# A change to a kernel

A Trainium2 kernel in raw Bass. Each change is traced through the code before it is run; then its result is given, and at the end why.

## The inputs

From the reference program:

~~~python
D_MODEL = 1024
BATCH = 1
SEQ = 512
DEPTH = 1
N_MEM = 256
EPS = 1e-6
GLA_HEADS = 4
GLA_DK = D_MODEL // (2 * GLA_HEADS)
GLA_DV = D_MODEL // GLA_HEADS
GLA_RANK = 16
GLA_GATE_NORM = 16.0
GLA_CHUNK = 64
DSA_HEADS = 8
DSA_KV_HEADS = 2
DSA_HD = D_MODEL // DSA_HEADS
IDX_HEADS = 8
IDX_DIM = 64
TOPK_MAX = 256
Q_BLOCK = 128
REL_BUCKETS = 32
REL_MAX_DIST = 128
X_HEADS = 4
X_HD = D_MODEL // X_HEADS
N_BRANCH = 3
SPLIT_SIZES = (
    GLA_HEADS * GLA_DK,
    GLA_HEADS * GLA_DK,
    GLA_HEADS * GLA_DV,
    GLA_RANK,
    GLA_HEADS * GLA_DV,
    DSA_HEADS * DSA_HD,
    DSA_KV_HEADS * DSA_HD,
    DSA_KV_HEADS * DSA_HD,
    IDX_HEADS * IDX_DIM,
    IDX_DIM,
    IDX_HEADS,
    DSA_HEADS * DSA_HD,
    X_HEADS * X_HD,
    X_HEADS * X_HD,
    N_BRANCH * D_MODEL,
)
W_IN_COLS = 11352
DEPTH_2 = 2
N_A_LAYERS = DEPTH_2 // 2
N_B_LAYERS = DEPTH_2 - N_A_LAYERS
HEAD_DIM = 64
ROPE_THETA = 10000.0
MLSTM_HEADS = 4
MLSTM_DQK = MLSTM_DV // 2
MLSTM_CHUNK = 64
def setup_inputs(seed=0):
    out = dict(first_inputs(seed))
    for name, value in second_inputs(seed + 1).items():
        if name != "x":
            out[name + "_2"] = value
    return out
def setup_inputs(seed=0):
    import zlib
    import numpy as np
    out = dict(_drawn_inputs(seed))
    spreads = {}
    factors = {'g_mem': 5.444,
     'g_mem_2': 3.64,
     'sinks_b_2': 27.334,
     'b_gla_a': 3.147,
     'g_gla': 2.872,
     'g_mlstm_out_2': 3.06,
     'g_kv_2': 8.0}
    for name, (base, spread) in spreads.items():
        noise = np.random.default_rng([zlib.crc32(name.encode()), seed]).standard_normal(out[name].shape)
        drawn = base * np.exp(spread * noise) if base else spread * noise
        out[name] = __import__('jax').numpy.asarray(drawn.astype(out[name].dtype))
    for name, factor in factors.items():
        out[name] = (out[name] * factor).astype(out[name].dtype)
    return out
~~~

## The kernel

This version passes the check below. Parts that the changes do not touch are left out, as marked.

~~~python
import math
from contextlib import ExitStack
import numpy as np
import concourse.bass as bass
from concourse import mybir
F32 = mybir.dt.float32
F32R = mybir.dt.float32r
I32 = mybir.dt.int32
U32 = mybir.dt.uint32
ALU = mybir.AluOpType
ACT = mybir.ActivationFunctionType
AX = mybir.AxisListType
P = 128
D = 1024
T = 512
NT = T // P
KT = D // P
C = 256
# ... lines 19 to 25 left out
X_H, X_HD = 4, 256
# ... lines 27 to 29 left out
MEM_H, MEM_HD = 4, 64
# ... lines 31 to 54 left out
        for half in range(2):
            order.append(6 * (block // 3) + 3 * half + block % 3)
    return order
SWA_ORDER = swa_columns()
# ... lines 59 to 117 left out
    def next(self, sem, by=1):
        self.at[sem.name] = self.at.get(sem.name, 0) + by
        self.eng.wait_ge(sem, self.at[sem.name])
    def link(self, instruction):
        self.links += 1
        instruction.then_inc(self.chain, 1)
        self.eng.wait_ge(self.chain, self.links)
def build(nc, stream, x_in, mem_in, mem2_in, consts, cols, gposts, wup, gmlb, pos_in, line, out):
    ctx = ExitStack()
    with ctx:
# ... lines 128 to 131 left out
            def place(tensor, at, shape, dt=F32):
                with ExitStack() as inner:
                    if at:
                        inner.enter_context(nc.sbuf_tensor(f"before_{tensor}", [P, int(at * 256)], F32))
                    return inner.enter_context(nc.sbuf_tensor(tensor, shape, dt))
# ... lines 137 to 145 left out
        small = sb("small", [P, 512])
        place, close = region("H", 32)
        hhi = place("hhi", 0, [P, KT, T], F32R)
        hlo = place("hlo", 16, [P, KT, T], F32R)
        o_ffn = place("o_ffn", 0, [P, NT, D])
        xn_ffn = place("xn_ffn", 16, [P, NT, D])
# ... lines 152 to 157 stand in the diff
        mo = place("mo", 28, [P, 2, T])
        close()
        place, close = region("XR", 16)
        X = place("X", 0, [P, NT, D])
# ... lines 162 to 169 left out
        place, close = region("R", 99)
# ... lines 171 to 240 left out
        rb = place("rb", 89, [P, NT, C])
        slg0 = place("slg0", 93, [P, 2, 2, C])
        memxb = place("memxb", 70, [P, 2, D])
        memjb = place("memjb", 62, [P, 2, D])
# ... lines 245 to 250 stand in the diff
        ahi = place("ahi", 0, [P, FFT, T], F32R)
        alo = place("alo", 44, [P, FFT, T], F32R)
# ... lines 253 to 259 stand in the diff
        u64 = K[:, K_U64:K_U64 + P]
        u128 = K[:, K_U128:K_U128 + P]
        ones = K[:, K_ONE:K_ONE + P]
        swa = K[:, K_SWA:K_SWA + C]
# ... lines 264 to 269 left out
        ss = small[:, 0:16]
        root = small[:, 16:32]
        rstd = small[:, 32:48]
        iwt = small[:, 48:80].rearrange("p (t h) -> p t h", t=NT)
        nmax = small[:, 80:88].rearrange("p (b t) -> p b t", b=2)
        psum_ = small[:, 340:348].rearrange("p (b t) -> p b t", b=2)
        prec = small[:, 360:368].rearrange("p (b t) -> p b t", b=2)
        top8 = small[:, 96:104]
        dec = small[:, 104:136].rearrange("p (h c) -> p h c", h=GLA_H)
        lgt = small[:, 136:168].rearrange("p (t g) -> p t g", t=NT)
        lex = small[:, 184:200].rearrange("p (t h) -> p t h", t=NT)
        lgf = small[:, 200:216].rearrange("p (t h) -> p t h", t=NT)
# ... lines 282 to 289 stand in the diff
        posi = small[:, 316:320].bitcast(I32)
        lden = small[:, 320:324]
        def seen(qt):
            return maskt[:, sum(MASK_COLS[:qt - 1]):sum(MASK_COLS[:qt])]
# ... lines 294 to 301 left out
        S = {}
# ... lines 303 to 310 left out
        for name in """x_loaded0 x_loaded1 x_loaded2 x_loaded3 vectors_loaded ident_loaded tables_loaded gate_w_loaded
# ... lines 312 to 316 left out
                score_masked lg_psum lg_ready p_exp p_norm p_turned pt_ready pv_psum o_copied o_sq o_sum o_root
# ... lines 318 to 325 left out
        def _(pe):
# ... lines 327 to 337 left out
            def gemm_features(hi, lo, groups=(0, P), tokens=T, arrival=None, between=None):
# ... lines 339 to 351 left out
            def gemm_tokens(hi, lo, width=C, tiles=NT, arrival=None, between=None):
                nonlocal n, m
                slot_begin()
                p = n % 2
                for t in range(tiles):
                    if between:
                        between(t)
                    out_ = PS[:, 2 * (m % 2) + t // 2, (t % 2) * C:(t % 2) * C + width]
                    for i, k in enumerate(row_order(m) if arrival is normed_twice else range(KT)):
                        if arrival and t == 0:
                            arrival(i)
                        last = three(out_, i, KT, (hi[:, k, t * P:t * P + P], lo[:, k, t * P:t * P + P]),
                                     (whi[:, p, k, 0:width], wlo[:, p, k, 0:width]))
                last.then_inc(slot_used[p], 1)
                n, m = n + 1, m + 1
# ... lines 367 to 407 left out
            def turn_normed(src, ready):
                stored()
                tiles = src.shape[1]
                for t in range(tiles):
                    w.next(ready)
                    for k in row_order(m):
                        last = nc.tensor.transpose(PS[:, k, t * P:t * P + P], src[:, t, k * P:k * P + P], ident)
# ... lines 415 to 423 left out
            def memory_pairs(q_, slot=None):
                def logits(u):
                    b = 0 if u else 4
                    for t in range(NT):
                        for i in range(2):
                            r = slice(MEM_HD * i, MEM_HD * i + MEM_HD)
                            last = nc.tensor.matmul(PS[:, b + 2 * i + t // 2, (t % 2) * C:(t % 2) * C + M],
                                                    q_[r, u, t * P:t * P + P], mk2[r, u, :], start=True, stop=True)
                            if t == NT - 1:
                                last.then_inc(S["lg_psum"], 1)
                def turn(h):
                    b = (0 if h // 2 else 4) + 2 * (h % 2)
                    w.next(S["p_norm"])
                    for j in range(2):
                        for t in range(NT):
                            last = nc.tensor.transpose(PS[:, b + j, t * P:t * P + P], xp2[:, h, t, j * P:j * P + P], ident)
# ... lines 440 to 449 left out
                logits(0)
# ... lines 451 to 453 left out
                logits(1)
                for h in range(3):
                    turn(h)
                values(0)
# ... lines 458 to 463 stand in the diff
                    pe.wait_ge(pair_free[query % 2], query // 2 + 1)
                    if h:
                        w.next(S["p_exp"])
                    for t in range(NT):
                        for i in range(2):
                            last = nc.tensor.matmul(PS[:, 4 + t // 2, (t % 2) * C:(t % 2) * C + M], xq[:, 2 * h + i, t * P:t * P + P],
                                                    mk[:, 2 * h + i, :], start=(i == 0), stop=(i == 1))
                    last.then_inc(S["lg_psum"], 1)
                def turn():
                    w.next(S["p_norm"])
                    if h:
                        w.next(S["o_copied"])
                    for j in range(2):
                        for t in range(NT):
                            last = nc.tensor.transpose(PS[:, 6 + j, t * P:t * P + P], xp[:, h % 2, t, j * P:j * P + P], ident)
# ... lines 479 to 486 left out
                return logits, turn, values
            def index_scores(qt, half):
                for h in range(4 * half, 4 * half + 4):
                    if qt > 1 or half:
# ... lines 491 to 494 left out
            def merge(beside=None, arrival=None, ahead=None):
                for c in range(4):
                    if c == 3 and ahead:
                        ahead()
                    gemm_features(hhi, hlo, between=beside if c == 0 else None)
# ... lines 500 to 504 left out
            gemm_features(hhi, hlo, groups=(0,), arrival=normed)
            gemm_features(hhi, hlo)
            pe.wait_ge(S["tables_loaded"], 16)
            pe.wait_ge(pair_free[0], 1)
            for t in range(NT):
                nc.tensor.transpose(PS[:, 4, t * 32:t * 32 + 32], spT[IDX_D:IDX_D + 32, t * P:t * P + P],
                                    ident[IDX_D:IDX_D + 32, IDX_D:IDX_D + 32])
            nc.tensor.matmul(PS[0:DSA_H, 5, 0:384], relb_v, hot, start=True, stop=True).then_inc(S["iw_turned"], 1)
            gemm_features(hhi, hlo)
# ... lines 514 to 615 left out
            def logits(u):
                pair_, qt = u // NT, u % NT
                if u:
                    w.next(S["lg_ready"])
                if qt == 0:
                    pe.wait_ge(pair_free[query_slot[pair_] % 2], query_slot[pair_] // 2 + 1)
                for i in range(2):
                    last = nc.tensor.matmul(PS[:, 4 + i, 0:(qt + 1) * P], dq[:, 2 * pair_ + i, qt * P:qt * P + P],
                                            dk[:, pair_ // 2, 0:(qt + 1) * P], start=True, stop=True)
                last.then_inc(S["lg_psum"], 1)
# ... lines 626 to 643 left out
            def units(first):
                def at(g, late):
# ... lines 646 to 648 left out
                    else:
                        turn(u)
                        if u + 1 < 4 * NT:
                            logits(u + 1)
                return at
            query_slot, value_slot = [m + 1, m + 3, m + 5, m + 7], m + 2
            gemm_features(hhi, hlo)
            gemm_features(hhi, hlo)
            gemm_tokens(hhi, hlo, between=lambda t: logits(0) if t == 2 else None)
            for c in range(7):
                gemm_features(hhi, hlo, between=units(2 * c))
# ... lines 660 to 662 left out
            def turn_memory():
                w.next(S["o_copied"])
                w.next(S["lg_ready"])
                w.next(S["p_exp"], 4 * NT)
                for t in range(2):
                    w.next(S["memn_ready"])
                    for k in range(KT):
                        last = nc.tensor.transpose(PS[:, 4 + k % 4, k // 4 * C + t * P:k // 4 * C + t * P + P],
                                                   memx[:, t, k * P:k * P + P], ident)
# ... lines 672 to 677 left out
            for c in range(4):
                gemm_tokens(cmhi, cmlo, tiles=2)
            heads = [cross_head(h, m + h) for h in range(X_H)]
            def cross_steps(c):
                def at(g, late):
                    q = 2 * g + late
                    if q == 1 and c < X_H:
# ... lines 685 to 687 left out
                    if q == 2 and c:
                        heads[c - 1][2]()
                return at
            gemm_features(hhi, hlo)
# ... lines 692 to 697 stand in the diff
            merge()
            def pair_split(i):
                if i % 2 == 0:
                    w.next(S["y_lo"])
            project(dhi, dlo, 4, pair_split)
            def feed_forward():
# ... lines 704 to 712 left out
                with pe.Fori(0, FFT // 2) as i:
                    for p, g, kk, mm in ((a, ga, ka, ma), (b, gb, kb, mb)):
                        pe.wait_ge(lo_ready[p], i + (kk + 1))
                        pe.wait_ge(pair_free[g], i + mm)
                        for j in range(2):
                            for at_, k in enumerate(order):
                                if p == a and j == 0 and at_ >= 2:
                                    pe.wait_ge(S["hlo_ready"], h0 + at_ - 1)
                                last = three(PS[:, 2 * g + j, :], at_, KT,
                                             (whi[:, p, k, j * P:j * P + P], wlo[:, p, k, j * P:j * P + P]),
                                             (hhi[:, k, :], hlo[:, k, :]))
# ... lines 724 to 748 left out
            for c in range(4):
# ... lines 750 to 755 left out
                elif c == 2:
                    w.next(S["logf_ready"])
                    nc.tensor.matmul(PS[:, 4, 0:16], u128, small[:, 200:216], start=True, stop=True).then_inc(S["cl_psum"], 1)
# ... lines 759 to 788 left out
            for k in range(6):
                if k >= 4:
                    w.next(S["y_lo"])
                for t in range(NT):
                    if k == 0:
                        w.next(S["hm_done"])
                    last = nc.tensor.transpose(PS[:, 4 + k % 4, t * P:t * P + P],
                                               hm[:, t].rearrange("p h d -> p (h d)")[:, k * P:k * P + P], ident)
# ... lines 797 to 803 left out
            gemm_tokens(hhi, hlo, arrival=normed_twice, between=lambda t: w.next(S["hlo_ready"]) if t == 2 else None)
# ... lines 805 to 808 left out
            def turn_rotated(src):
                b = other_pair()
                w.next(S["rope_done"])
                for j in range(2):
                    for t in range(NT):
                        last = nc.tensor.transpose(PS[:, b + j, t * P:t * P + P], src[:, t, j * P:j * P + P], ident)
                    last.then_inc(S["rope_turned"], 1)
            def turn_memory_half(first):
                b = other_pair()
                for t in range(2):
                    if first == 0:
                        w.next(S["memn_ready"])
                    for i in range(4):
                        last = nc.tensor.transpose(PS[:, b + i % 2, i // 2 * C + t * P:i // 2 * C + t * P + P],
                                                   memxb[:, t, (first + i) * P:(first + i) * P + P], ident)
                        if t:
                            last.then_inc(S["norm_turned"], 1)
            def logits(u):
                pair_, half = u // 2, u % 2
                if u:
                    w.next(S["lg_ready"])
                for t in (2 * half, 2 * half + 1):
                    k0, o0 = max(t - 1, 0) * P, 0 if t else P
                    for i in range(2):
                        r = slice(SW_HD * i, SW_HD * i + SW_HD)
                        last = nc.tensor.matmul(PS[:, 4 + i, (t % 2) * C + o0:(t % 2) * C + C], qrT[r, pair_, t * P:t * P + P],
                                                krT[r, pair_ // 3, k0:t * P + P], start=True, stop=True)
                last.then_inc(S["lg_psum"], 1)
            def turn(u):
                w.next(S["p_norm"])
                if u:
# ... lines 840 to 846 stand in the diff
                if u == 0:
                    pe.wait_ge(pair_free[value_slot % 2], value_slot // 2 + 1)
                for j, (t, b) in enumerate(swa_blocks(u % 2)):
                    for i in range(2):
                        h = SWA_ORDER[2 * (u // 2) + i]
# ... lines 852 to 864 left out
            def memory_turn(h):
                w.next(S["mp_norm"])
                for j in range(2):
                    for t in range(NT):
                        last = nc.tensor.transpose(PS[:, 2 * (h % 2) + j, t * P:t * P + P], xp2[:, h, t, j * P:j * P + P], ident)
# ... lines 870 to 878 left out
                last.then_inc(S["mpv_psum"], 1)
            gemm_tokens(bhi, blo, between=lambda t: turn_rotated(skr) if t == 3 else None)
            w.next(S["rot_copied"], 2)
# ... lines 882 to 898 stand in the diff
                    turn_rotated(skr)
            def beside_memory_queries(g, late):
                if late:
                    values(2 + g)
                    if g == 0:
# ... lines 904 to 923 stand in the diff
            w.next(S["rot_copied"], 2)
            gemm_features(bhi, blo, between=beside_memory_queries)
            w.next(S["hlo_ready"], 4)
            gemm_features(mhib, mlob, tokens=M, between=beside_memory_keys)
# ... lines 928 to 952 stand in the diff
            values(11)
            memory_turn(3)
            memory_values(1)
            w.next(S["lg_ready"])
# ... lines 957 to 962 left out
        def _(act):
            w = Waits(act, S["act_chain"])
            n = m = 0
            def copy(out_, in_, scale=1.0, func=ACT.Copy):
                return nc.scalar.activation(out_, in_, func, scale=scale)
# ... lines 968 to 986 left out
            def store_features(dst, c, scale=1.0, tokens=T):
                computed()
                taken(copy(dst[:, 2 * c:2 * c + 2, :], pair()[:, :, 0:tokens], scale))
            def store_tokens(dst, c, scale=1.0, tiles=NT, func=ACT.Copy):
                computed()
                taken(copy(dst[:, :, c * C:(c + 1) * C], pair_tokens()[:, 0:tiles, :], scale, func))
# ... lines 993 to 997 left out
            def row_root(src, junk, t, out_, signal):
                w.link(nc.scalar.activation(junk[:, t], src[:, t], ACT.Square, accum_out=ss[:, out_ + t:out_ + t + 1]))
                nc.scalar.activation(root[:, out_ + t:out_ + t + 1], ss[:, out_ + t:out_ + t + 1], ACT.Sqrt, bias=epsv,
                                     scale=1.0 / D).then_inc(S[signal], 1)
# ... lines 1002 to 1081 left out
            def row_exps(p, b, h):
                for t in range(NT):
                    last = nc.scalar.activation(p[:, t, :], PS[:, b + t // 2, (t % 2) * C:(t % 2) * C + C], ACT.Exp,
                                                bias=nmax[:, h % 2, t:t + 1], accum_out=psum_[:, h % 2, t:t + 1])
# ... lines 1086 to 1093 left out
            def cross_exps(h):
                w.next(S["lg_ready"])
                row_exps(xp[:, h % 2], 4, h).then_inc(S["p_exp"], 1)
# ... lines 1097 to 1102 left out
            def memory_pairs(dst, beside=None, slot=None):
                def bank(h):
                    return (0 if h // 2 else 4) + 2 * (h % 2)
                def exps(h):
                    w.next(S["lg_ready"])
                    row_exps(xp2[:, h], bank(h), h).then_inc(S["p_exp"], 1)
# ... lines 1109 to 1153 left out
            nc.scalar.activation(lscr[:, :, :], lscr[:, :, :], ACT.Ln, bias=1.0).then_inc(S["la_exp"], 1)
# ... lines 1155 to 1164 left out
            for h in range(GLA_H):
# ... lines 1166 to 1169 left out
                copy(ge[:, h % 2, 1, :], PS[:, 4 + h, :], -1.0 / GLA_NORM, ACT.Exp).then_inc(S["eb_ready"], 1)
# ... lines 1171 to 1206 left out
            def exps(u):
                w.next(S["lg_ready"])
                L = (u % NT + 1) * P
                for i in range(2):
                    last = nc.scalar.activation(lg[:, u % 2, i, 0:L], lg[:, u % 2, i, 0:L], ACT.Exp,
                                                bias=nmax[:, u % 2, i:i + 1], accum_out=psum_[:, u % 2, i:i + 1])
                last.then_inc(S["p_exp"], 1)
# ... lines 1214 to 1301 left out
            for c in range(4):
# ... lines 1303 to 1307 left out
                if c == 1:
# ... lines 1309 to 1313 left out
                    nc.scalar.activation(lex[:, :, :], lex[:, :, :], ACT.Ln, bias=1.0).then_inc(S["la_exp"], 1)
            w.next(S["lb_psum"])
            copy(Lb[:, :, :], PS[:, 4:8, :]).then_inc(S["lb_ready"], 1)
            for h in range(ML_H):
# ... lines 1318 to 1320 left out
                for s in range(NT):
                    for j in range(s, NT):
                        js = slice(j * P, j * P + P)
                        src, bias = (at[:, s, js], 0.0) if j == s else (Lb[:, h, js], bi[:, s, j, h:h + 1])
                        last = nc.scalar.activation(at[:, s, js], src, ACT.Exp, bias=bias)
# ... lines 1326 to 1331 left out
                for t in range(NT):
                    w.link(nc.scalar.activation(ljunk[:, :], hm[:, t, h, :], ACT.Square,
                                                accum_out=ss[:, 4 * t + h:4 * t + h + 1]))
            nc.scalar.activation(root[:, 0:16], ss[:, 0:16], ACT.Sqrt, bias=epsv, scale=1.0 / ML_DV).then_inc(S["hm_root"], 1)
# ... lines 1336 to 1344 left out
            for before, ks in ((0, row_order(m)[:1]), (1, row_order(m)[1:])):
                split_before = w.at[S["norm_turned"].name] + before
                upper(V_KV, hhi, ks)
# ... lines 1348 to 1359 left out
            def upper_half(first):
                b = 2 * ((m + 1) % 2)
                w.next(S["norm_turned"], 4)
                for i in range(4):
                    if i >= 2:
                        act.wait_ge(S["hlo_ready"], w.at[S["norm_turned"].name] - 4 + KT + i - 1)
                    k = first + i
                    copy(mhib[:, k, :], PS[:, b + i % 2, i // 2 * C:i // 2 * C + C], V[:, V_MEM1 + k:V_MEM1 + k + 1])\
# ... lines 1368 to 1380 stand in the diff
                w.next(S["p_turned"])
                blocks = len(swa_blocks(u % 2))
                copy(spt[:, :, 0:blocks, :], PS[:, 6:8, 0:blocks * P].rearrange("p i (b q) -> p i b q", q=P)).then_inc(S["pt_ready"], 1)
            def output(u):
                w.next(S["pv_psum"])
                q0 = 2 * P * (u % 2)
                for i in range(2):
                    h = SWA_ORDER[2 * (u // 2) + i]
                    r = slice(SW_HD * (h % 2), SW_HD * (h % 2) + SW_HD)
                    last = copy(so[r, h // 2, q0:q0 + 2 * P], PS[r, 6, 0:2 * P])
                last.then_inc(S["o_copied"], 1)
            def memory_exps(h):
                w.next(S["mlg_ready"])
                for t in range(NT):
                    last = nc.scalar.activation(xp2[:, h, t, :], PS[:, 2 * (h % 2) + t // 2, (t % 2) * C:(t % 2) * C + C], ACT.Exp,
                                                bias=nmaxm[:, h, t:t + 1], accum_out=psumm[:, h, t:t + 1])
                last.then_inc(S["mp_exp"], 1)
# ... lines 1398 to 1403 left out
            def output_pair(c, done):
                w.next(S["o_copied"], done)
                output_part(so, c, yhi[:, 2 * c:2 * c + 2, :])
# ... lines 1407 to 1412 left out
            exps(0)
            store_tokens(sv, 0)
            turned(0)
# ... lines 1416 to 1468 stand in the diff
            memory_turned(3)
            memory_output(1)
            w.next(S["mo_copied"], 2)
# ... lines 1472 to 1475 left out
        def _(dve):
# ... lines 1477 to 1487 left out
            def passed(count=1):
                nonlocal n, m
                for _ in range(count):
# ... lines 1491 to 1495 left out
            def norm_rows(t, src, dst, at_, roots, signal):
                w.next(roots)
                w.link(V_.reciprocal(rstd[:, at_ + t:at_ + t + 1], root[:, at_ + t:at_ + t + 1]))
                V_.tensor_scalar(dst[:, t], src[:, t], rstd[:, at_ + t:at_ + t + 1], None, ALU.mult).then_inc(signal, 1)
# ... lines 1500 to 1502 left out
            def lower(gain, hi, lo, ks=None):
                for k in ks or row_order(m):
                    w.next(S["hhi_ready"])
                    V_.scalar_tensor_tensor(lo[:, k, :], PS[:, k, 0:hi.shape[2]], V[:, gain + k:gain + k + 1],
                                            hi[:, k, :], ALU.mult, ALU.subtract).then_inc(S["hlo_ready"], 1)
            def take_output(o, c, banks, free):
                for half in (slice(0, 2), slice(2, 4)):
                    w.next(S["o_sq"], 2)
                    last = V_.tensor_tensor(o[:, half, c * C:(c + 1) * C], banks[:, half],
                                            gpost[:, c * C:(c + 1) * C].unsqueeze(1).broadcast_to([P, 2, C]), ALU.mult)
                last.then_inc(free, 1)
            def last_slot(o, normed, bank, more):
                nonlocal n
                w.link(V_.tensor_reduce(first_mean, part[:, :, 0:3], AX.X, ALU.add))
                V_.tensor_scalar(first_mean, first_mean, 1.0 / D, EPS, ALU.mult, ALU.add).then_inc(S["o_sum"], 1)
                for t in range(NT):
                    w.next(S["o_sq"])
                    V_.tensor_tensor(o[:, t, 3 * C:], PS[:, bank + t, 0:C], gpost[:, 3 * C:], ALU.mult).then_inc(S["last_free"], 1)
# ... lines 1521 to 1523 left out
                    V_.scalar_tensor_tensor(X[:, t], o[:, t], rstd[:, t:t + 1], X[:, t], ALU.mult, ALU.add).then_inc(S["x_new"], 1)
# ... lines 1525 to 1544 left out
            def output_lower(o, c):
                output_part(o, c, yhi[:, 2 * c:2 * c + 2, :], ylo[:, 2 * c:2 * c + 2, :])
            def z_products(o):
                for c in range(4):
                    oc = o[:, 2 * c:2 * c + 2, :]
                    dve.wait_ge(pair_free[m % 2], m // 2 + 1)
                    V_.tensor_tensor(oc, oc, ztmp[:, :, :], ALU.mult).then_inc(S["z_prod"], 1)
                    passed()
                    output_lower(o, c)
            def merge(branch, beside=None, ahead=None):
                nonlocal n, m
                for c in range(4):
# ... lines 1557 to 1564 left out
                    V_.tensor_tensor(gprod[:, :, :], pair(), gsig[:, :, :], ALU.mult).then_inc(pair_free[m % 2], 1)
                    dve.wait_ge(pair_free[m % 2], m // 2 + 1)
                    last = V_.tensor_tensor(mc, mc, gprod[:, :, :], ALU.add)
                    if branch == 2:
                        last.then_inc(S["merged_ready"], 1)
                    else:
                        w.link(last)
                    passed()
                    if branch == 2:
# ... lines 1574 to 1585 stand in the diff
                return V_.tensor_reduce(nmax[:, h % 2, :], PS[:, b:b + 2, :].rearrange("p b (u c) -> p (b u) c", u=2),
                                        AX.X, ALU.max, negate=True)
            def lower_memory():
                for k in range(KT):
                    w.next(S["hhi_ready"])
                    V_.scalar_tensor_tensor(cmlo[:, k, :], PS[:, 4 + k % 4, k // 4 * C:k // 4 * C + C], V[:, V_MEM + k:V_MEM + k + 1],
                                            cmhi[:, k, :], ALU.mult, ALU.subtract).then_inc(S["hlo_ready"], 1)
            def cross_softmax(h):
                w.next(S["lg_psum"])
                row_peaks(h, 4).then_inc(S["lg_ready"], 1)
                scale(h, xp[:, h % 2], NT)
            def memory_pairs(beside=None, slot=0):
                for u in range(2):
                    for h in (2 * u, 2 * u + 1):
                        w.next(S["lg_psum"])
                        row_peaks(h, (0 if u else 4) + 2 * (h % 2)).then_inc(S["lg_ready"], 1)
                    for h in (2 * u, 2 * u + 1):
                        scale(h, xp2[:, h], NT)
# ... lines 1604 to 1608 left out
                w.next(S["p_turned"], MEM_H)
            def index_sum(qt, half):
                score = seen(qt)
                for h in range(4 * half, 4 * half + 4):
                    w.next(S["relu_ready"])
                    r_, iw = relu[:, h % 4, 0:(qt + 1) * P], iwt[:, qt, h:h + 1]
                    if h == 0:
                        last = V_.tensor_scalar(score, r_, iw, None, ALU.mult)
                    else:
                        last = V_.scalar_tensor_tensor(score, r_, iw, score, ALU.mult, ALU.add)
                    last.then_inc(S["relu_used"], 1)
                    w.next(S["relu_used"])
            def take(qt, rounds, first=False, last=False):
# ... lines 1622 to 1626 left out
                if last:
                    w.link(V_.tensor_scalar(seen(qt), seen(qt), TAKEN, NEG, ALU.not_equal, ALU.mult))
# ... lines 1629 to 1631 left out
            lower(V_PRE, hhi, hlo)
# ... lines 1633 to 1635 left out
            V_.tensor_scalar(iwt, PS[:, 4, 0:128].rearrange("p (t c) -> p t c", t=NT)[:, :, 16:24],
                             IDX_H ** -0.5, IDX_D ** -0.5, ALU.mult, ALU.mult).then_inc(S["special_ready"], 1)
# ... lines 1638 to 1655 left out
            for h in range(GLA_H):
# ... lines 1657 to 1662 left out
                V_.tensor_tensor(gq[:, h, :], gq[:, h, :], up, ALU.mult).then_inc(S["gk_ready"], 1)
# ... lines 1664 to 1700 left out
            def z_gain(c):
                for v in range(2):
                    V_.scalar_tensor_tensor(go[:, 2 * c + v, :], go[:, 2 * c + v, :], V[:, V_GLA + v:V_GLA + v + 1],
                                            zbuf[:, 2 * c + v, :], ALU.mult, ALU.mult).then_inc(S["z_gain"], 1)
# ... lines 1705 to 1709 left out
            V_.reciprocal(rstd16, root[:, 0:16]).then_inc(S["gla_rstd"], 1)
# ... lines 1711 to 1715 left out
            for h in range(GLA_H):
                w.next(S["z_gain"], 2)
                gh = go[:, 2 * h:2 * h + 2, :]
                V_.tensor_tensor(gh, gh, PS[:, 4 + h, :].unsqueeze(1).broadcast_to([P, 2, T]), ALU.mult).then_inc(S["z_prod"], 1)
# ... lines 1720 to 1724 left out
            for c in range(4):
# ... lines 1726 to 1728 left out
                V_.tensor_tensor(merged[:, 2 * c:2 * c + 2, :], pair(), gsig4[:, c], ALU.mult).then_inc(pair_free[m % 2], 1)
# ... lines 1730 to 1733 left out
            def peaks(u):
                heads, qt = 2 * (u // NT), u % NT
                w.next(S["lg_psum"])
                L = (qt + 1) * P
                near = min(L, C)
                l_ = lg[:, u % 2, :, 0:L]
                mask = seen(qt) if qt else dcm
                w.link(V_.tensor_tensor(l_, PS[:, 4:6, 0:L], mask.unsqueeze(1).broadcast_to([P, 2, L]), ALU.add))
                w.link(V_.tensor_tensor(l_[:, :, L - near:L], l_[:, :, L - near:L], tbias[:, heads:heads + 2, C - near:C], ALU.add))
                V_.tensor_reduce(nmax[:, u % 2, 0:2], l_, AX.X, ALU.max, negate=True).then_inc(S["lg_ready"], 1)
            def spread(u):
                scale(u, lg[:, u % 2, :, 0:(u % NT + 1) * P], 2)
            def z_product(c):
# ... lines 1747 to 1749 left out
                V_.tensor_tensor(oc, oc, ztmp[:, :, :], ALU.mult).then_inc(S["z_prod"], 1)
# ... lines 1751 to 1778 left out
            def feed_forward(gain, loads, more=True):
# ... lines 1780 to 1786 left out
                with dve.Fori(0, FFT // 2) as i:
# ... lines 1788 to 1791 left out
                    V_.tensor_tensor(fa[:, :, :], PS[:, 2 * pu:2 * pu + 2, :], fs[:, :, :], ALU.mult).then_inc(pair_free[pu], 1)
                    dve.wait_ge(pair_free[pu], i + ((m + 1) // 2 + 1))
                    V_.tensor_copy(small[:, 336:337], fa[:, 0, 0:1]).then_inc(S["ffn_a"], 1)
# ... lines 1795 to 1821 left out
            V_.tensor_tensor(lgt, PS[:, 4, 0:32].rearrange("p (t g) -> p t g", t=NT),
                             V[:, V_BG:V_BG + 8].unsqueeze(1).broadcast_to([P, NT, 8]), ALU.add).then_inc(S["gate_soft"], 1)
            w.next(S["gate_abs"])
            V_.tensor_scalar(lgt, lgt, SOFTCAP, None, ALU.mult).then_inc(S["gate_exp"], 1)
# ... lines 1826 to 1866 left out
            for t in range(NT):
                for h in range(ML_H):
                    last = V_.scalar_tensor_tensor(hm[:, t, h, :], hm[:, t, h, :], rstd16[:, 4 * t + h:4 * t + h + 1],
                                                   lo[:, t, h * ML_DV:(h + 1) * ML_DV], ALU.mult, ALU.mult)
# ... lines 1871 to 1879 left out
            for ks in (row_order(m)[:1], row_order(m)[1:]):
                lower(V_KV, hhi, hlo, ks)
# ... lines 1882 to 1887 left out
            w.link(V_.tensor_tensor(ang, posf.unsqueeze(2).broadcast_to([P, NT, 32]),
                                    inv.unsqueeze(1).broadcast_to([P, NT, 32]), ALU.mult))
            for j in range(2):
                w.link(V_.tensor_scalar(ki, ang, 1.0 / (2 * math.pi), 0.25 * (1 - j), ALU.mult, ALU.add))
                w.link(V_.tensor_copy(kf, ki))
                w.link(V_.scalar_tensor_tensor(arg, kf, -TURN[0], ang, ALU.mult, ALU.add))
                w.link(V_.scalar_tensor_tensor(arg, kf, -TURN[1], arg, ALU.mult, ALU.add))
                w.link(V_.scalar_tensor_tensor(arg, kf, -TURN[2], arg, ALU.mult, ALU.add))
                if j == 0:
                    w.link(V_.tensor_scalar(arg, arg, math.pi / 2, None, ALU.add))
                V_.tensor_scalar(cs[:, j], arg, PI_IN, -PI_IN, ALU.min, ALU.max).then_inc(S["rope_arg"], 1)
                w.next(S["rope_sin"])
            V_.memset(slg0[:, :, 0, 0:P], 0.0)
            w4 = "p t (h a d) -> p t h a d"
            xc, xs = (b_.rearrange(w4, a=2, d=32) for b_ in (ra, rb))
            def rotate_products(src, slot):
                dve.wait_ge(pair_free[slot % 2], slot // 2 + 1)
                x = src.rearrange(w4, a=2, d=32)
                cos = cs[:, 0].unsqueeze(2).broadcast_to([P, NT, 8, 32])
                sin = cs[:, 1].unsqueeze(2).broadcast_to([P, NT, 4, 32])
                V_.tensor_tensor(ra[:, :, :].rearrange("p t (h d) -> p t h d", d=32), src.rearrange("p t (h d) -> p t h d", d=32),
                                 cos, ALU.mult)
                V_.tensor_tensor(xs[:, :, :, 0, :], x[:, :, :, 1, :], sin, ALU.mult)
                w.link(V_.tensor_tensor(xs[:, :, :, 1, :], x[:, :, :, 0, :], sin, ALU.mult))
            def rotate_sums(dst, turned=0):
                if turned:
                    w.next(S["rope_turned"], turned)
                y = dst.rearrange(w4, a=2, d=32)
                V_.tensor_tensor(y[:, :, :, 0, :], xc[:, :, :, 0, :], xs[:, :, :, 0, :], ALU.subtract)
                V_.tensor_tensor(y[:, :, :, 1, :], xc[:, :, :, 1, :], xs[:, :, :, 1, :], ALU.add).then_inc(S["rope_done"], 1)
# ... lines 1918 to 1937 stand in the diff
                                 AX.X, ALU.max, negate=True).then_inc(S["mlg_ready"], 1)
            def memory_scale(h):
                w.next(S["mp_exp"])
                w.link(V_.reciprocal(precm[:, h, :], psumm[:, h, :]))
                V_.tensor_tensor(xp2[:, h], xp2[:, h], precm[:, h, :].unsqueeze(2).broadcast_to([P, NT, M]), ALU.mult)\
                    .then_inc(S["mp_norm"], 1)
            def lower_half(first):
                b = 2 * ((m + 1) % 2)
                for i in range(4):
                    w.next(S["hhi_ready"])
                    k = first + i
                    V_.scalar_tensor_tensor(mlob[:, k, :], PS[:, b + i % 2, i // 2 * C:i // 2 * C + C], V[:, V_MEM1 + k:V_MEM1 + k + 1],
                                            mhib[:, k, :], ALU.mult, ALU.subtract).then_inc(S["hlo_ready"], 1)
            rotate_products(sk[:, :, :], m)
            rotate_sums(skr[:, :, :])
            passed()
            rotate_products(sq[:, 0], m)
            rotate_sums(sqra[:, :, :])
            passed()
            norm_memory(memxb)
            passed()
# ... lines 1959 to 1966 stand in the diff
            peaks(2)
            spread(2)
# ... lines 1969 to 2005 stand in the diff
            project(4, xn, 4)
            feed_forward(V_FFN1, 5, more=False)
        @block.gpsimd
        def _(pool):
            w = Waits(pool, S["pool_chain"])
            def gain(i):
                if i:
                    pool.wait_ge(S["x_new"], NT * i)
                pool.dma_start(gpost[:, :], gposts[i:i + 1, :].broadcast_to([P, D])).then_inc(S["gpost_loaded"], 16)
# ... lines 2015 to 2022 left out
            pool.dma_start(bass.AP(line.tensor, 0, [[LINE_HEAD, DSA_H], [LINE + 1, P], [1, 384]]),
                           linet[:, :].unsqueeze(1).broadcast_to([DSA_H, P, 384])).then_inc(S["line_stored"], 16)
# ... lines 2025 to 2035 left out
            w.next(S["o_copied"], X_H)
# ... lines 2037 to 2039 left out
            pool.dma_start(gmb[:, :], gmlb.broadcast_to([P, 768])).then_inc(S["gml_loaded"], 16)
# ... lines 2041 to 2104 left out
        for name, row, tiles, column, width, place in pieces:
# ... lines 2106 to 2137 left out
~~~

## The check

Each version is built for the chip and then run in the instruction-level simulator with its race detector on. The run must end, and the outputs must be finite and agree with the reference within bounds. A version can fail by a data race, a semaphore race, a deadlock, NaN or inf, wrong values, a read of memory that it has not written, or a refusal by the build. The simulator fills memory that was never written with NaN and refuses most reads of bytes that still belong to an earlier tile. The race detector takes semaphore waits and drains, with what follows from them, as order. Queue order serves between TensorE's matmuls and transposes, except in the row-tile case below; on another engine it does not order a compute instruction's write after an earlier compute instruction's read, whatever the distance. It also counts as data races, when nothing orders them, two engines on one PSUM bank and 32-partition quadrant, reads included; two matmuls from different row tiles of one tiling mode into one bank and quadrant; and two Pool instructions in which different Q7 cores both read or both write the same 16 partitions, the cores being counted from each operand's start partition. A wait on an engine's compute instruction covers its earlier compute instructions. Most reads of SBUF or PSUM bytes last written under another tensor's name are refused, padding included.

## Change 1, to the kernel above

~~~diff
--- before.py
+++ after.py
@@ -152,6 +152,7 @@
         mlob = place("mlob", 0, [P, KT, M], F32R)
         mhib = place("mhib", 8, [P, KT, M], F32R)
         slg1 = place("slg1", 16, [P, 2, 2, C])
+        slg2 = place("slg2", 20, [P, 2, 2, C])
         spt = place("spt", 24, [P, 2, 4, P])
         xp2 = place("xp2", 0, [P, MEM_H, NT, M])
         xpt2 = [place("xpt2a", 16, [P, 2, 2, T]), place("xpt2b", 0, [P, 2, 2, T])]
@@ -245,6 +246,7 @@
         so = place("so", 62, [P, 6, T])
         skr = place("skr", 81, [P, NT, C])
         krT = place("krT", 85, [P, 2, T])
+        slg_first = place("slg_first", 66, [P, 2, 2, C])
         sqra = place("sqra", 32, [P, NT, C])
         xpt1 = [place("xpt1a", 32, [P, 2, T]), place("xpt1b", 81, [P, 2, T])]
         cs = place("cs", 97, [P, 2, NT, 32])
@@ -253,7 +255,7 @@
         fa = place("fa", 88, [P, 2, T])
         fs = place("fs", 92, [P, 2, T])
         close()
-        slg = [slg0, slg1]
+        slg = [slg0, slg_first, slg2] + [slg0, slg1, slg2] * 3
         PS = ctx.enter_context(nc.psum_tensor("PS", [P, 8, 512], F32))
         low = slice(IDX_D, BIAS_ROW + 1)
         ident = K[:, K_ID:K_ID + P]
@@ -282,8 +284,8 @@
         bi = small[:, 216:280].rearrange("p (s j h) -> p s j h", s=4, j=4)
         rstd16 = small[:, 280:296]
         nsink = small[:, 296:308]
-        esink = small[:, 352:360].rearrange("p (b t) -> p b t", b=2)
         nmaxm, psumm, precm = (small[:, i:i + 16].rearrange("p (h t) -> p h t", h=MEM_H) for i in (384, 400, 416))
+        nmaxs, psums, precs, esink = (small[:, i:i + 12].rearrange("p (b j) -> p b j", b=3) for i in (432, 444, 456, 468))
         part = small[:, 368:384].rearrange("p (t c) -> p t c", t=NT)
         first_mean = small[:, 324:328]
         posf = small[:, 312:316]
@@ -458,6 +460,7 @@
                 turn(3)
                 values(1)
                 w.next(S["p_exp"], MEM_H)
+                w.next(S["lg_ready"], MEM_H)
                 w.next(S["o_copied"], 2)
             def cross_head(h, query):
                 def logits():
@@ -692,6 +695,7 @@
             for c in range(X_H + 1):
                 gemm_features(hhi, hlo, between=cross_steps(c))
             w.next(S["p_exp"])
+            w.next(S["lg_ready"], X_H)
             w.next(S["o_copied"])
             gemm_features(hhi, hlo)
             gemm_features(hhi, hlo)
@@ -840,7 +844,7 @@
                     w.next(S["o_copied"])
                 for i in range(2):
                     for j, (t, b) in enumerate(swa_blocks(u % 2)):
-                        last = nc.tensor.transpose(PS[:, 6 + i, j * P:j * P + P], slg[u % 2][:, i, t % 2, b * P:b * P + P], ident)
+                        last = nc.tensor.transpose(PS[:, 6 + i, j * P:j * P + P], slg[u][:, i, t % 2, b * P:b * P + P], ident)
                 last.then_inc(S["p_turned"], 1)
             def values(u):
                 w.next(S["pt_ready"])
@@ -882,17 +886,17 @@
             gemm_tokens(bhi, blo, between=lambda t: turn_rotated(sqra) if t == 3 else None)
             w.next(S["rot_copied"], 2)
             value_slot = m
-            gemm_tokens(hhi, hlo, between=lambda t: logits(0) if t == 1 else None)
+            gemm_tokens(hhi, hlo, between=lambda t: logits(t // 2) if t % 2 else None)
             def beside_queries(t):
                 if t == 0:
                     turn(0)
-                    logits(1)
+                    logits(2)
                 elif t == 1:
                     values(0)
                     turn_memory_half(0)
                 elif t == 2:
                     turn(1)
-                    logits(2)
+                    logits(3)
                 else:
                     values(1)
                     w.next(S["hlo_ready"], 4)
@@ -904,20 +908,20 @@
                         turn_memory_half(4)
                 else:
                     turn(2 + g)
-                    logits(3 + g)
+                    logits(4 + g)
             def beside_memory_keys(g, late):
                 if g == 0:
                     if late:
                         values(4)
                     else:
                         turn(4)
-                        logits(5)
+                        logits(6)
                 elif not late:
                     turn_rotated(sqra)
             def beside_memory_values(t):
                 if t == 0:
                     turn(5)
-                    logits(6)
+                    logits(7)
                 else:
                     values(5)
             gemm_tokens(bhi, blo, between=beside_queries)
@@ -928,25 +932,24 @@
             w.next(S["rot_copied"], 2)
             gemm_tokens(mhib, mlob, tiles=2, between=beside_memory_values)
             turn(6)
-            logits(7)
+            logits(8)
             stored()
             memory_logits(0)
             values(6)
             turn(7)
-            logits(8)
+            logits(9)
             values(7)
             turn(8)
-            logits(9)
+            logits(10)
             memory_turn(0)
             values(8)
             memory_turn(1)
             turn(9)
-            logits(10)
+            logits(11)
             memory_values(0)
             values(9)
             memory_logits(1)
             turn(10)
-            logits(11)
             values(10)
             turn(11)
             memory_turn(2)
@@ -1368,13 +1371,13 @@
                         .then_inc(S["hhi_ready"], 1)
             def exps(u):
                 w.next(S["lg_ready"])
-                pair_, half = u // 2, u % 2
+                pair_, half, b = u // 2, u % 2, u % 3
                 for i in range(2):
                     h = SWA_ORDER[2 * pair_ + i]
                     for t in range(2):
-                        j, l_ = 2 * i + t, slg[half][:, i, t, 0 if half or t else P:C]
-                        nc.scalar.activation(l_, l_, ACT.Exp, bias=nmax[:, half, j:j + 1], accum_out=psum_[:, half, j:j + 1])
-                    last = nc.scalar.activation(esink[:, half, 2 * i:2 * i + 2], nmax[:, half, 2 * i:2 * i + 2], ACT.Exp,
+                        j, l_ = 2 * i + t, slg[u][:, i, t, 0 if half or t else P:C]
+                        nc.scalar.activation(l_, l_, ACT.Exp, bias=nmaxs[:, b, j:j + 1], accum_out=psums[:, b, j:j + 1])
+                    last = nc.scalar.activation(esink[:, b, 2 * i:2 * i + 2], nmaxs[:, b, 2 * i:2 * i + 2], ACT.Exp,
                                                 bias=V[:, V_SINK + h:V_SINK + h + 1])
                 last.then_inc(S["p_exp"], 1)
             def turned(u):
@@ -1416,53 +1419,53 @@
             exps(1)
             output(0)
             upper_half(0)
+            exps(2)
             turned(1)
-            exps(2)
             output(1)
+            exps(3)
             rotated(qrT[:, 2:4])
             store_tokens(sq[:, 2], 0, SW_HD ** -0.5)
             turned(2)
-            exps(3)
             output(2)
             upper_half(4)
+            exps(4)
             turned(3)
-            exps(4)
             output(3)
+            exps(5)
             store_features(mqb, 0, MEM_HD ** -0.5)
             turned(4)
-            exps(5)
             output(4)
+            exps(6)
             rotated(qrT[:, 4:6])
             store_features(mk2, 0, tokens=M)
             turned(5)
-            exps(6)
             output(5)
+            exps(7)
+            output_pair(0, 6)
             store_tokens(mv2, 0, tiles=2)
             turned(6)
-            exps(7)
             output(6)
-            output_pair(0, 7)
+            exps(8)
             memory_exps(0)
             turned(7)
-            exps(8)
             output(7)
+            exps(9)
             memory_exps(1)
             turned(8)
-            exps(9)
             output(8)
+            exps(10)
             memory_turned(0)
             memory_turned(1)
             turned(9)
-            exps(10)
+            exps(11)
             memory_output(0)
             output(9)
+            memory_exps(2)
             turned(10)
-            exps(11)
             output(10)
-            output_pair(1, 4)
-            memory_exps(2)
+            memory_exps(3)
             turned(11)
-            memory_exps(3)
+            output_pair(1, 5)
             memory_turned(2)
             output(11)
             output_pair(2, 1)
@@ -1574,12 +1577,9 @@
                         w.next(S["y_hi"])
                         V_.tensor_tensor(dlo[:, 2 * c:2 * c + 2, :], mc, dhi[:, 2 * c:2 * c + 2, :], ALU.subtract)\
                             .then_inc(S["y_lo"], 1)
-            def scale(u, p, count, sink=False):
+            def scale(u, p, count):
                 w.next(S["p_exp"])
                 sums, r = psum_[:, u % 2, 0:count], prec[:, u % 2, 0:count]
-                if sink:
-                    w.link(V_.tensor_tensor(r, sums, esink[:, u % 2, :], ALU.add))
-                    sums = r
                 w.link(V_.reciprocal(r, sums))
                 V_.tensor_tensor(p, p, r.unsqueeze(2).broadcast_to([P, count, p.shape[2]]), ALU.mult).then_inc(S["p_norm"], 1)
             def row_peaks(h, b):
@@ -1918,20 +1918,27 @@
                 w.next(S["rope_done"])
             def peaks(u):
                 w.next(S["lg_psum"])
-                half, h = u % 2, SWA_ORDER[2 * (u // 2)]
-                l_, ps_ = slg[half], PS[:, 4:6, :].rearrange("p i (t c) -> p i t c", t=2)
-                peak = nmax[:, half, :].rearrange("p (i t) -> p i t", i=2)
+                half, b, h = u % 2, u % 3, SWA_ORDER[2 * (u // 2)]
+                l_, ps_ = slg[u], PS[:, 4:6, :].rearrange("p i (t c) -> p i t c", t=2)
+                peak = nmaxs[:, b, :].rearrange("p (i t) -> p i t", i=2)
                 if half:
                     w.link(V_.tensor_tensor(l_[:, :, :, :], ps_, swa.unsqueeze(1).unsqueeze(1).broadcast_to([P, 2, 2, C]), ALU.add))
                     w.link(V_.tensor_reduce(peak, l_[:, :, :, :], AX.X, ALU.max, negate=True))
                 else:
+                    if u in (2, 4):
+                        V_.memset(l_[:, :, 0, 0:P], 0.0)
                     V_.tensor_tensor(l_[:, :, 0, P:C], ps_[:, :, 0, P:C], swa[:, P:C].unsqueeze(1).broadcast_to([P, 2, P]), ALU.add)
                     w.link(V_.tensor_tensor(l_[:, :, 1, :], ps_[:, :, 1, :], swa.unsqueeze(1).broadcast_to([P, 2, C]), ALU.add))
                     V_.tensor_reduce(peak[:, :, 0], l_[:, :, 0, P:C], AX.X, ALU.max, negate=True)
                     w.link(V_.tensor_reduce(peak[:, :, 1], l_[:, :, 1, :], AX.X, ALU.max, negate=True))
                 V_.tensor_tensor(peak, peak, nsink[:, h:h + 4:3].unsqueeze(2).broadcast_to([P, 2, 2]), ALU.min).then_inc(S["lg_ready"], 1)
             def spread(u):
-                scale(u, slg[u % 2][:, :, :, :].rearrange("p i t c -> p (i t) c"), 4, True)
+                w.next(S["p_exp"])
+                b = u % 3
+                p = slg[u][:, :, :, :].rearrange("p i t c -> p (i t) c")
+                w.link(V_.tensor_tensor(precs[:, b, :], psums[:, b, :], esink[:, b, :], ALU.add))
+                w.link(V_.reciprocal(precs[:, b, :], precs[:, b, :]))
+                V_.tensor_tensor(p, p, precs[:, b, :].unsqueeze(2).broadcast_to([P, 4, C]), ALU.mult).then_inc(S["p_norm"], 1)
             def memory_peaks(h):
                 w.next(S["mlg_psum"])
                 V_.tensor_reduce(nmaxm[:, h, :], PS[:, 2 * (h % 2):2 * (h % 2) + 2, :].rearrange("p b (u c) -> p (b u) c", u=2),
@@ -1959,8 +1966,8 @@
             peaks(0)
             rotate_products(sq[:, 1], m - 1)
             spread(0)
+            peaks(1)
             rotate_sums(skr[:, :, :], 2)
-            peaks(1)
             passed()
             spread(1)
             lower_half(0)
@@ -1969,37 +1976,37 @@
             peaks(3)
             passed()
             rotate_products(sq[:, 2], m - 1)
+            rotate_sums(sqra[:, :, :], 2)
             spread(3)
-            rotate_sums(sqra[:, :, :], 2)
             lower_half(4)
             peaks(4)
             spread(4)
+            peaks(5)
             passed()
-            peaks(5)
             spread(5)
+            peaks(6)
             passed()
-            peaks(6)
             spread(6)
+            peaks(7)
+            output_lower(so, 0)
             passed()
-            peaks(7)
+            spread(7)
+            peaks(8)
             memory_peaks(0)
             memory_peaks(1)
-            spread(7)
-            output_lower(so, 0)
-            peaks(8)
-            memory_scale(0)
             spread(8)
             peaks(9)
-            memory_scale(1)
+            memory_scale(0)
             spread(9)
             peaks(10)
+            memory_scale(1)
             spread(10)
+            peaks(11)
             memory_peaks(2)
             memory_peaks(3)
-            peaks(11)
             spread(11)
+            memory_scale(2)
             output_lower(so, 1)
-            memory_scale(2)
             memory_scale(3)
             output_lower(so, 2)
             output_part(mo, 0, yhi[:, 6:8, :], ylo[:, 6:8, :])
~~~

### Trace

1. Hunks in order.
- `slg2` placed in H at 20 KiB, [P,2,2,C], 4 KiB.
- `slg_first` placed in R at 66 KiB, 4 KiB.
- `slg` becomes a 12-entry list: slg0, slg_first, slg2, then slg0, slg1, slg2 three times.
- `esink` leaves small[352:360]; `nmaxs`, `psums`, `precs`, `esink` take small 432, 444, 456, 468, 12 columns each.
- PE `memory_pairs`: adds `w.next(S["lg_ready"], MEM_H)`.
- PE after the cross steps: adds `w.next(S["lg_ready"], X_H)`.
- PE `turn`: reads `slg[u]`.
- PE schedule: `logits(u)` (banks 4, 5) issued one unit earlier.
- ACT `exps`: `slg[u]`, statistics slot `u % 3`.
- ACT schedule: reordered; `output_pair` counts 7,4,1 become 6,5,1.
- DVE `scale`: loses the sink branch.
- DVE `peaks`/`spread`: `slg[u]`, slot `u % 3`, memset for u in (2, 4).
- DVE schedule: reordered.

2. Space and legality. small ends at 468+12 = 480 of 512; `precm` ends at 432, so no overlap. `slg2` covers H 20–24, between `slg1` (16–20) and `spt` (24–28). `slg_first` covers R 66–70, ending where `memxb` starts. The memset targets SBUF from VectorE, which is legal.

3. `lg_ready` count on PE. `Waits.next` counts cumulatively per engine. DVE increments: 16 from the sparse `peaks`, 4 from `cross_softmax`, 4 from `memory_pairs`, 12 from the windowed `peaks`. PE before the change: 15 in `logits`, 1 in `turn_memory`, none printed for cross or memory heads, so its count lagged by 8 and `logits(u)` passed at once. The two added waits add X_H = 4 and MEM_H = 4. Each follows a `p_exp` wait whose ACT producer itself waited on `lg_ready`, so both are already met. Now `logits(u)` waits for `peaks(u-1)`, which orders its write to banks 4, 5 after the DVE read. `logits(1..11)` consume 11 and the final `w.next(S["lg_ready"])` the twelfth. The number of `memory_pairs` calls is left out; PE and DVE each add 4 per call.

4. Deadlock, first trips. Does the earlier `logits` form a cycle?
- PE `logits(0)` at t=1, `logits(1)` at t=3; the latter needs `peaks(0)`, which needs only `lg_psum`.
- ACT `exps(0)`, `store_tokens(sv, 0)`, `turned(0)`. `turn(0)` needs `spread(0)`, which precedes `peaks(1)` on DVE.
- `logits(2)` needs `peaks(1)`, now ahead of `rotate_sums(skr, 2)`.
- ACT `exps(2)` follows `upper_half(0)`; DVE `peaks(2)` follows `lower_half(0)`, which needs `upper_half(0)`. PE `turn_memory_half(0)` at t=1 needs neither. `logits(3)` needs `peaks(2)`: reachable.
- `values(1)` needs `turned(1)` after `exps(2)`: reachable.
- ACT `exps(3)` precedes `rotated(qrT[:, 2:4])`; `peaks(3)` needs only `logits(3)`.
No cycle so far.

5. Middle trips. DVE `rotate_products(sq[:, 2])` needs ACT `store_tokens(sq[:, 2])`, after `rotated`, after PE `turn_rotated(skr)` at t=3; that gemm completes. `spread(3)` follows, and `turn(3)` needs it. `turn_memory_half(4)` comes at g=0 late, before `turn(3)`. `logits(5)` needs `peaks(4)` after `lower_half(4)`, after ACT `upper_half(4)`, which follows `output(2)`; `values(2)` was issued. `logits(4)` (pair 2) reads `qrT[:, 2]` after `w.next(S["rot_copied"], 2)`. `logits(8)` (pair 4) follows the third such wait. ACT `exps(6)` precedes `rotated(qrT[:, 4:6])`; `logits(6)` is issued at g=0. Each wait has an earlier producer.

6. Last trips. `output_pair(0, 6)` follows `output(5)`: six increments. `output_pair(1, 5)` follows `output(10)`: eleven. `output_pair(2, 1)`: twelve. DVE `memory_peaks(0)` needs `memory_logits(0)` after `logits(8)` and `stored()`; `logits(8)` needs `peaks(7)`, earlier. `memory_turn(0)` needs `memory_scale(0)` after `peaks(9)`; `logits(9)` is issued before. `memory_turn(1)` needs `memory_scale(1)` after `peaks(10)`; `logits(10)` precedes it. `memory_peaks(2)` needs `memory_logits(1)`, after `values(9)`, needing `turned(9)`, before `exps(11)`. `turn(10)` needs `spread(10)`, before `peaks(11)`. The chain terminates.

7. Reuse of three buffers. `peaks(u)` writes the buffer `turn(u-3)` read. It waits `lg_psum` from `logits(u)`, issued after `turn(u-2)`; a wait on an engine's compute instruction covers its earlier compute instructions, so the read is covered. `nmaxs` slot b: read by `exps(u-3)`, covered by `spread(u-3)`'s `p_exp` wait. `psums`/`esink`: `exps(u)` waits `lg_ready` from `peaks(u)`, which covers `spread(u-3)`. `precs` in `spread(u)` is rewritten after linked waits in later steps.

8. Zero block. Even units leave [:, :, 0, 0:P] unwritten, and `spread` reads it. Unit 0: existing memset of `slg0`. Unit 2: `slg2`, memset. Unit 4: first use of `slg1`, memset. Units 6, 8, 10 reuse buffers of units 3, 5, 7, fully written with finite probabilities, scaled again. `swa_blocks` is left out; the `PS[:, 6:8, 0:blocks * P]` copy and `k0, o0` show t=0 has no earlier block, and unit 0's zero block would add nothing if turned, though stale data would. The memset precedes the `w.link` on the second add, so `spread`'s read is ordered. Is the memset ordered after earlier users? It follows the `lg_psum` wait.

9. Aliases in H. `slg2` (20–24) lies over `hlo` (16–32). `peaks(2)` follows `logits(2)`, issued after the `gemm_tokens(hhi, hlo)` finished issuing, so its reads are covered. Unit 1 is computed inside that gemm, which is why it uses `slg_first`. `xpt2a` [P,2,2,T] covers 16–24, both `slg1` and `slg2`. The body of ACT `memory_turned` is left out, so which buffer heads 0, 1 write is not printed. By the printed placements, `xpt2b` at 0–8 overlays `xp2` heads 0, 1 (4 KiB each), and `xpt2a` is index 0. In the passing order `memory_turned(0)`, `(1)` came after `output(8)`, while `slg1` still served units 9 and 11; a write to 16–20 there would destroy unit 9, and ACT `exps(9)` read it before, with `turn(9)` after `memory_turn(1)`. So heads 0, 1 did not write `xpt2a` in the passing code, which reached `turn(9)` intact; the windowed layer uses another mapping. `memory_turned(2)` comes after `turned(11)` in both orders, when `slg1` (unit 10) and `slg2` (unit 11) have been turned.

10. Alias in R. `slg_first` (66–70) overlaps `memjb` (62–70) and `so` (62–74, 2 KiB per block; blocks 2, 3). `memjb` is the junk of the memory norm, done before DVE's `norm_memory(memxb)` root waits, ahead of `peaks(1)`. `so` blocks: `SWA_ORDER` gives heads 0,3 for pair 0 (blocks 0, 1), and 1,4 for pair 1 (blocks 0, 2). Block 2 is first written by `output(2)`, after `pv_psum` from `values(2)`, which follows `turn(1)`. `spread(1)` is covered through `p_norm`. `output_pair(0)` needs heads 0–3: units 0–5, matching 6. `output_pair(1)` needs heads 4–7: head 7 is pair 4, units 8–9, within 11.

11. Weighing. Counts on `lg_ready` and `o_copied` balance, no wait cycle appears, and each reuse has a covering wait. The riskiest new access is `slg_first` under `so` block 2, closed by `w.next(S["pv_psum"])` in `output(2)`; next is `slg2` under `xpt2a`, whose writer is left out. The version is expected to pass.

Verdict before the run: it passes the check (chance of passing: 66 in 100).

### Result

The version passed the check. It also gave the right result on a Trainium2 chip.

## Why change 1 passed

A near version read memory that it had not written, or went out of bounds:

~~~text
RuntimeError: Attempt to read data for sbuf tensor slg2 (id: 25) accessed memory that's potentially conflicting with
  - hlo (line 136, 
~~~

From that version to this one:

~~~diff
--- before.py
+++ after.py
@@ -1926,4 +1926,6 @@
                     w.link(V_.tensor_reduce(peak, l_[:, :, :, :], AX.X, ALU.max, negate=True))
                 else:
+                    if u in (2, 4):
+                        V_.memset(l_[:, :, 0, 0:P], 0.0)
                     V_.tensor_tensor(l_[:, :, 0, P:C], ps_[:, :, 0, P:C], swa[:, P:C].unsqueeze(1).broadcast_to([P, 2, P]), ALU.add)
                     w.link(V_.tensor_tensor(l_[:, :, 1, :], ps_[:, :, 1, :], swa.unsqueeze(1).broadcast_to([P, 2, C]), ALU.add))
~~~

The risk lay in the block that even units never compute. For even `u`, `peaks` writes only `l_[:, :, 0, P:C]` and `l_[:, :, 1, :]`, and `exps` skips the same 128 columns, but `spread` scales the whole buffer: `p = slg[u][:, :, :, :].rearrange("p i t c -> p (i t) c")`.

The passing kernel gave even units `slg0` alone, protected by `V_.memset(slg0[:, :, 0, 0:P], 0.0)`. The new list gives unit 2 `slg2` (H 20–24 KiB) and unit 4 `slg1` (16–20 KiB) as first users, both over `hlo` (16–32 KiB). The rule comes from the check and the message: most reads of bytes last written under another tensor's name are refused.

`if u in (2, 4): V_.memset(l_[:, :, 0, 0:P], 0.0)` writes those bytes under the new name. It follows `w.next(S["lg_psum"])`, whose `logits(2)` is issued after the matmuls of `gemm_tokens(hhi, hlo, ...)`, and the later `w.link` orders it before `spread`. Units 6, 8, 10 inherit buffers fully written by units 3, 5, 7.

The near version lacks these two lines, and its message names `slg2` against `hlo`; the message as shown names no instruction, and the first read of that block in the printed code is the multiply in `spread(2)`. The same fault on `slg1` at unit 4 is not run. Whether the stale block would reach an output on a chip is not run; `swa_blocks` is left out.

The trace in hindsight. Step 8 decided it, finding the unwritten block and the memset for units 2 and 4; step 9 placed `slg2` over `hlo`. Step 5 miscounts: "`logits(8)` (pair 4) follows the third such wait"; four `w.next(S["rot_copied"], 2)` are printed, `logits(4)` follows the third and `logits(8)` needs the fourth. Step 7's "writes the buffer `turn(u-3)` read" fails at u = 4: unit 4 uses `slg1`, unit 1 `slg_first`. Steps 3 (lag of 8), 8 (`swa_blocks`), 9 (writer of `xpt2a`) and 10 (`memjb`) rested on left-out lines; the pass settles that none caused a deadlock, race or refused read.

To carry over. When a change rotates units over more buffers, list each buffer's first user and compare the region that unit writes with the region its later instructions read. A gap in a buffer placed over another tensor, if a later instruction such as the multiply in `spread` reads it, needs a write under the new name first, or a read that leaves it out.
